# A change to a kernel

A Trainium2 kernel in raw Bass. Each change is traced through the code before it is run; then its result is given, and at the end why.

## The inputs

From the reference program:

~~~python
D_MODEL = 1024
BATCH = 1
SEQ = 256
DEPTH = 2
N_META = 16
N_A_LAYERS = DEPTH // 2
N_B_LAYERS = DEPTH - N_A_LAYERS
CONV_W = 3
N_HEADS = 8
QK_NOPE_DIM = 128
QK_ROPE_DIM = 64
V_DIM = 128
Q_RANK = 384
KV_RANK = 256
ROPE_THETA = 10000.0
Q_BLOCK = 128
N_GROUPS = 8
EXPERTS_PER_GROUP = 8
N_EXPERTS = N_GROUPS * EXPERTS_PER_GROUP
TOP_K_IN_GROUP = 2
D_EXPERT = 256
EXPERT_BLOCK = 128
NORM_EPS = 1e-6
MIX_WIDTH = 2 * D_MODEL
HEAD_DIM = 128
HGRN_WIDTH = MIX_WIDTH // 2
NSA_WIDTH = MIX_WIDTH - HGRN_WIDTH
HGRN_HEADS = HGRN_WIDTH // HEAD_DIM
NSA_HEADS = NSA_WIDTH // HEAD_DIM
NSA_KV_GROUPS = 2
NSA_HEADS_PER_GROUP = NSA_HEADS // NSA_KV_GROUPS
KV_WIDTH = NSA_KV_GROUPS * HEAD_DIM
N_BRANCHES = 3
HGRN_CHUNK = 64
CMP_BLOCK = 32
CMP_STRIDE = 16
SEL_BLOCK = 64
N_SELECT = 16
WINDOW = 512
ROPE_THETA_2 = 500000.0
ROT_DIM = HEAD_DIM // 4
FORCE_SCORE = 1e4
IN_COLS = sum(IN_SPLITS)
_drawn_inputs = setup_inputs
def setup_inputs(seed=0):
    out = dict(first_inputs(seed))
    for name, value in second_inputs(seed + 1).items():
        if name != "x":
            out[name + "_2"] = value
    return out
def setup_inputs(seed=0):
    import zlib
    import numpy as np
    out = dict(_drawn_inputs(seed))
    spreads = {}
    factors = {'kv_norm_g': 6.676,
     'ckv_norm_g': 6.503,
     'cq_norm_g': 8.0,
     'cmp_pos_k_2': 8.0,
     'cmp_b1_k_2': 64.0,
     'cmp_b1_v_2': 8.0}
    for name, (base, spread) in spreads.items():
        noise = np.random.default_rng([zlib.crc32(name.encode()), seed]).standard_normal(out[name].shape)
        drawn = base * np.exp(spread * noise) if base else spread * noise
        out[name] = __import__('jax').numpy.asarray(drawn.astype(out[name].dtype))
    for name, factor in factors.items():
        out[name] = (out[name] * factor).astype(out[name].dtype)
    return out
~~~

## The kernel

This version passes the check below. Parts that the changes do not touch are left out, as marked.

~~~python
from contextlib import ExitStack
import concourse.bass as bass
from concourse import mybir
F32 = mybir.dt.float32
BF16 = mybir.dt.bfloat16
F32R = mybir.dt.float32r
I32 = mybir.dt.int32
U32 = mybir.dt.uint32
ALU = mybir.AluOpType
ACT = mybir.ActivationFunctionType
AX = mybir.AxisListType.X
P = 128
D = 1024
DC = D // P
META = 16
SEQ = 256
T = META + SEQ
TT = 3
TP = TT * P
HEADS = 8
EPS = 1e-6
UNIT = 2048
RING = 6
PAIRS_OF_SLOTS = RING // 2
# ... lines 25 to 27 left out
QUADS = NE // 4
SLOT = 32
ROUNDS = -(-T // SLOT)
QU = 12
MLA_SCALE = 192.0 ** -0.5
NSA_SCALE = 128.0 ** -0.5
MASKED = -1e30
NCMP = 15
LEVELS = (64, 32, 16, 8, 4, 2)
CHUNK = 64
PAIRS = 2 * HEADS
LN_LEAST = 2.0 ** -63
CONV_UNITS = 16
MLA_UNITS = 12
L2_UNITS = 42
FIRST_2 = CONV_UNITS + MLA_UNITS
ARENA = 28272
F_F, F_Q, F_NQ, F_KS, F_KW, F_KC, F_VC, F_HZ, F_NZ = 0, 8, 16, 24, 26, 28, 30, 32, 40
SPLITS = dict(hq=1024, hf=1024, hi=1024, hz=1024, nq=1024, kc=256, vc=256, ks=256, vs=256, kw=256, vw=256, ng=24, nz=1024)
def units_2():
    at, first = 0, {}
    for k, n in SPLITS.items():
        first[k] = at
# ... lines 51 to 57 left out
    return out, first["ng"]
# ... lines 59 to 74 stand in the diff
HGRN_AT = {1: 0, 2: 1, 4: 2, 5: 3}
MAKES = FIRST + [m for job in JOBS for m in job] + BEFORE_HEADS + IN_HEADS
def tiles_2():
    at, out = 0, {}
    for what, n in MAKES:
        at += 2 if what == "unit" else 1
# ... lines 81 to 100 stand in the diff
SMALL = dict(upper=P, mask=P)
VEC = dict(mix0=8, mix1=8, ffn0=8, ffn1=8, convw=24, kvg=8, ckvg=2, cqg=3, fing=8,
           pre0=8, pre1=8, post0=8, post1=8, lbl=16, on0=1, on1=1,
# ... lines 104 to 106 left out
    at, out = 0, {}
# ... lines 108 to 113 left out
VEC_AT, VEC_N = offsets(VEC)
# ... lines 115 to 117 left out
    def next(self, sem, k=1):
        self.seen[sem.name] = self.seen.get(sem.name, 0) + k
        self.eng.wait_ge(sem, self.seen[sem.name])
# ... lines 121 to 123 left out
        self.sem = sem
    def link(self, ins, sem=None):
        sem = sem or self.sem
        ins.then_inc(sem, 1)
        self.next(sem)
def build(nc, h_in, consts_in, vecs_in, dense, experts, out):
    with ExitStack() as ctx:
        def sb(name, shape, dt=F32):
            return ctx.enter_context(nc.sbuf_tensor(name, shape, dt))
        def sem(name):
            return ctx.enter_context(nc.semaphore(name))
        def sb_both(name, shape, split=None):
            with nc.sbuf_tensor(name + "_parts", split or shape, F32R) as parts:
                pass
# ... lines 138 to 166 stand in the diff
            def __call__(self, *shape):
                n = 1
                for k in shape:
                    n *= k
                v = self.of[:, self.at:self.at + n]
                self.at += n
                assert self.at <= ARENA, self.at
                if len(shape) == 2:
                    v = v.rearrange("p (a b) -> p a b", a=shape[0])
                if len(shape) == 3:
                    v = v.rearrange("p (a b c) -> p a b c", a=shape[0], b=shape[1])
                return v
# ... lines 179 to 185 stand in the diff
        dve_chain, act_chain = sem("dve_chain"), sem("act_chain")
        cv_pe, cv_c, cv_y = sem("cv_pe"), sem("cv_c"), sem("cv_y")
        pr_done, pr_add = sem("pr_done"), sem("pr_add")
# ... lines 189 to 192 left out
        route = {n: sem(n) for n in "x_gain lg_done r_root xr_done xr_ready dg_ready exp_done route_ready rank_done iter_ready".split()}
        ml = {n: sem(f"mla_{n}") for n in ("a_done a_copied pj_done pj_copied krot_done kr_ready rot_done q_ready sc_done "
                                           "mx_ready e_done p_ready pt_done pt_copied pv_done o_ready").split()}
        b2 = {n: sem(f"b2_{n}") for n in (
# ... lines 197 to 204 stand in the diff
            if u < RING:
# ... lines 206 to 208 left out
        cv_yt, cv_yh, cv_n, cv_nh = a(DC, T), a(DC, T), a(DC, T), a(DC, T)
# ... lines 210 to 214 left out
        cv_ns, cv_ys = [x_upper, x_lower], [y_hi, y_lo]
# ... lines 216 to 220 left out
        r8 = [a(TT, 8) for _ in range(10)]
# ... lines 222 to 227 stand in the diff
        ml_kn, ml_qn = ml_kv, ml_q
# ... lines 229 to 231 left out
        ml_ckvn, _, ml_cqn, _ = a(2, T), a(2, T), a(3, T), a(3, T)
# ... lines 233 to 251 left out
        ml_os, ml_kvs, ml_qs, ml_ckvs, ml_cqs = [o_hi, o_lo], [kv_hi, kv_lo], [q_hi, q_lo], [c_hi, c_lo], [d_hi, d_lo]
        a = Place()
        b_at_0 = a.at
        b_n, b_p, b_v = a(DC, SEQ), a(48, SEQ), a(6, 2, SEQ)
        over = a.at
        b_g, b_k, b_b, b_ke, b_qe = (a(HEADS, SEQ) for _ in range(5))
# ... lines 258 to 260 left out
        c1_parts = [x[:, HEADS * SEQ:HEADS * SEQ + P] for x in (hT[:, :, :].rearrange("p c t -> p (c t)"), x2_flat)]
        ax = VEC_AT["wr0"][0]
        b_ax = vecs[:, ax:ax + HEADS * P].rearrange("p (h t) -> p h t", h=HEADS)
        a = Place(ax + HEADS * P, vecs)
# ... lines 265 to 272 stand in the diff
        n_kp = [a(32, 2, NCMP), a(32, 2, NCMP)]
# ... lines 274 to 286 left out
        def _(sp):
# ... lines 288 to 291 left out
            for n, x in enumerate(tokens_in):
                sp.dma_start(wide(hT[:, :, :])[:, n * half:n * half + half], h_in[:, n * half:n * half + half]).then_inc(x, 16)
            free = [None] * RING
            n_dense = 0
# ... lines 296 to 309 stand in the diff
                    slot = u if u < RING else u - RING
                    use = (free if u < RING else free_more)[slot]
                    if use:
                        sp.wait_ge(*use)
# ... lines 314 to 355 left out
        def _(pe):
            t = Turns(pe)
            n_unit, n_res, n_tile, n_split = 0, 0, 0, 0
            def mm(o, lhsT, rhs, k, n):
                return pe.matmul(o, lhsT, rhs, start=(k == 0), stop=(k == n - 1))
            def mm3(o, lhsT, rhs, k, n):
                pe.matmul(o, lhsT[0], rhs[0], start=(k == 0), stop=False)
                pe.matmul(o, lhsT[0], rhs[1], start=False, stop=False)
                return pe.matmul(o, lhsT[1], rhs[0], start=False, stop=(k == n - 1))
            def whole_unit(a, b):
                nonlocal n_unit
                (slot, _, count), n_unit = PLAN[n_unit], n_unit + 1
                pe.wait_ge(landed[slot], count)
                return ring[:, slot, 0:a * b].rearrange("p (a b) -> p a b", a=a)
            def unit(a, b, begun=False):
                nonlocal n_unit, n_split
                (slot, _, _), n_unit, n_split = PLAN[n_unit], n_unit + 1, n_split + 1
                pe.wait_ge(w_ready, 2 * n_split - begun)
                return [ring_parts[:, x, 0:a * b].rearrange("p (a b) -> p a b", a=a) for x in (PAIRS_OF_SLOTS + slot, slot)]
# ... lines 375 to 377 left out
            def both(views, *index):
                return [x[(slice(None), *index)] for x in views]
            every = slice(None)
            def norm_sum(sq, n, w, bank):
                for c in range(n):
                    t.next(nrm_sq)
                    m = mm(psum[:, bank, 0:w], C("ones"), sq[:, c, :], c, n)
                m.then_inc(nrm_sum, 1)
            def keep_clock(bank, n):
                for _ in range(n):
                    mm(psum[:, bank, :], C("ones"), consts[:, 0:512], 0, 1)
            def split(n):
                for _ in range(n):
                    t.next(x_lo)
                    yield
# ... lines 393 to 409 left out
            def residual(layer, src):
# ... lines 411 to 415 left out
                for u in range(4):
                    w = unit(8, 256, begun=True)
                    for half in range(2):
                        if n_res >= 2:
                            pe.wait_ge(pr_add, n_res - 1)
# ... lines 421 to 427 stand in the diff
                            logits(layer, 2 * u + half - 2)
                logits(layer, DC - 2)
                logits(layer, DC - 1).then_inc(route["lg_done"], 1)
            def conv():
# ... lines 432 to 434 left out
                for j in range(4):
                    for part in range(3):
                        w = unit(8, 256, begun=True)
                        for half in range(2):
                            n = 6 * j + 2 * part + half
                            if n >= 8:
                                pe.wait_ge(cv_y, 2 * ((n - 8) // 6) + half + 1)
                            for k in range(8):
                                rest(half, k)
# ... lines 444 to 450 stand in the diff
# ... lines 451 to 510 left out
            def mla():
# ... lines 512 to 627 left out
                residual(1, ml_os)
# ... lines 629 to 635 stand in the diff
# ... lines 636 to 638 left out
                def bank(only=None):
# ... lines 640 to 645 left out
                    free = n_tile - (1 if only == 7 else 2)
                    pe.wait_ge(b2["pj_copied"], free)
# ... lines 648 to 665 stand in the diff
                            m = mm3(o, both(b_ns, k, cut), both(w, k, every), k, 8)
                        else:
                            m = mm3(o, both(w, k, cut), both(b_ns, k, every), k, 8)
                    m.then_inc(b2["pj_done"], 1)
                def make(what, n):
# ... lines 671 to 701 left out
                    if what == "crot":
                        o = psum[0:32, bank(), 0:2 * NCMP]
                        pe.wait_ge(b2["pj_copied"], first_tile + MADE["c2", 0])
                        m = mm(o, C("rotn")[0:32, :], wide(n_kc[0:32]), 0, 1)
# ... lines 706 to 715 stand in the diff
# ... lines 716 to 833 left out
# ... lines 834 to 841 stand in the diff
        def _(act):
            t = Chain(act, act_chain)
            def square(o, i):
                act.activation(o, i, ACT.Square).then_inc(nrm_sq, 1)
            def root_table():
                act.activation(eps_root[:, :], eps[:, :], ACT.Sqrt)
            def norm_root(n, w, bank, loaded=False):
                if not loaded:
                    root_table()
                t.next(nrm_sum)
                act.activation(root[:, 0:w], psum[:, bank, 0:w], ACT.Sqrt, scale=1.0 / n, bias=eps[:, :]).then_inc(nrm_root, 1)
# ... lines 853 to 855 left out
            def upper(last):
                while to_split and to_split[0] <= last:
                    slot, _, count = PLAN[to_split.pop(0)]
                    act.wait_ge(landed[slot], count)
                    copy(ring_parts[:, PAIRS_OF_SLOTS + slot, :], ring[:, slot, :]).then_inc(w_hi, 1)
            def upper_chunk(parts, whole, c):
                copy(parts[0][:, c, :], whole[:, c, :]).then_inc(x_hi, 1)
            def conv():
                for c in range(DC):
                    if c % (DC // 2) == 0:
# ... lines 866 to 878 stand in the diff
                        act.wait_ge(cv_pe, 6 * j + 3 + half)
                        if j:
                            act.wait_ge(cv_y, 2 * (j - 1) + half + 1)
# ... lines 882 to 889 left out
            def moe(layer):
# ... lines 891 to 914 left out
                with act.Fori(0, n) as i:
# ... lines 916 to 919 left out
# ... lines 920 to 935 stand in the diff
# ... lines 936 to 989 left out
                for h in range(HEADS):
# ... lines 991 to 1001 left out
                    copy(ml_o[:, h, :], psum[:, 6, 0:T]).then_inc(ml["o_ready"], 1)
                    if h == HEADS - 2:
                        upper(u + 10)
# ... lines 1005 to 1012 stand in the diff
# ... lines 1013 to 1038 left out
                    if what == "crot":
# ... lines 1040 to 1053 stand in the diff
                    land(*m, layer)
                f = wide(b_ke)
                act.wait_ge(b2["pj_copied"], LAYER_TILES * layer + 8)
                act.activation(wide(b_g), f, ACT.Sigmoid)
# ... lines 1058 to 1068 stand in the diff
                    if job < 8:
# ... lines 1070 to 1128 left out
                for c in range(DC):
# ... lines 1130 to 1132 left out
                    copy(b_p[:, c, :], psum[:, c, 0:SEQ]).then_inc(b2["wo_copied"], 1)
                norm_root(D, SEQ, 0)
            conv()
# ... lines 1136 to 1164 stand in the diff
                        t.next(b2["oh_hi"])
# ... lines 1166 to 1206 stand in the diff
                for o, gain, signal, parts in outs:
                    for c in range(n + 1):
                        if c < n:
                            v.scalar_tensor_tensor(o[:, c, 0:w], x[:, c, :], gain[:, c:c + 1], root[:, 0:w], ALU.mult, ALU.mult)\
                             .then_inc(signal, 1)
                        if parts and c:
                            t.next(hi)
                            v.tensor_tensor(parts[1][:, c - 1, :], o[:, c - 1, 0:w], parts[0][:, c - 1, :], ALU.subtract)\
                             .then_inc(lo, 1)
                    t.next(signal, n)
            def tt(o, a, b, op, sem=None):
                t.link(v.tensor_tensor(o, a, b, op), sem)
            def ts(o, a, s1, op1, s2=None, op2=None, sem=None):
                t.link(v.tensor_scalar(o, a, s1, s2, op1, op2) if op2 else v.tensor_scalar(o, a, s1, None, op1), sem)
# ... lines 1221 to 1224 left out
            def rep(a, n):
                return a.unsqueeze(len(a.shape)).to_broadcast([*a.shape, n])
            def rep_mid(a, n):
                return a.unsqueeze(1).to_broadcast([a.shape[0], n, a.shape[1]])
            def residual(layer):
                s = moe_sem[layer]
                gain = V(f"ffn{layer}")
                for c in range(DC):
# ... lines 1233 to 1238 left out
                        v.memset(mo_stw, 0.0).then_inc(s["stw_done"], 1)
# ... lines 1240 to 1256 stand in the diff
                        v.wait_ge(cv_pe, 6 * j + 5 + half)
                        tt(cv_z[:, 2:T + 2], cv_csb[:, half, :], psum[:, (6 * j + 4 + half) % 8, 0:T], ALU.mult)
                        ts(cv_t, cv_z[:, 0:T], cw[:, 0, c:c + 1], ALU.mult)
# ... lines 1260 to 1265 stand in the diff
                if layer == 0:
                    t.next(late_in, 48)
                v.wait_ge(route["lg_done"], layer + 1)
# ... lines 1269 to 1323 left out
                ts(r_n, r_n, float(QUADS), ALU.mult)
# ... lines 1325 to 1330 stand in the diff
                    v.wait_ge(s["st_ready"], i + 1)
# ... lines 1332 to 1346 left out
                v.wait_ge(s["add_done"], n * DC + 1)
# ... lines 1348 to 1353 stand in the diff
                tt(x, x, tmp, ALU.add, sem)
            def mla():
                for st in ml_st:
                    for x in st:
                        v.memset(x, 1.0)
# ... lines 1359 to 1370 stand in the diff
# ... lines 1371 to 1380 left out
                def probs(h):
# ... lines 1382 to 1384 left out
                    for i in range(TT):
# ... lines 1386 to 1391 stand in the diff
                for h in range(HEADS):
                    if h + 1 < HEADS:
# ... lines 1394 to 1399 stand in the diff
# ... lines 1400 to 1406 left out
                tt(b_lb[:, 1], b_lbt[:, 0], b_lbt[:, 1], ALU.add)
# ... lines 1408 to 1431 stand in the diff
                    if job < len(LEVELS):
# ... lines 1433 to 1467 left out
                def positions(kv):
                    landed_by("unit", (U_KC, U_VC)[kv])
                    x = b_p[:, (F_KC, F_VC)[kv]:(F_KC, F_VC)[kv] + 2, :]
                    pos = V(f"pos{'kv'[kv]}{layer}").rearrange("p (l o) -> p l o", l=2)
                    for part in range(2):
                        src = x[:, :, 16 * part:16 * part + 16 * NCMP].rearrange("p g (n l) -> p l g n", l=16)
# ... lines 1474 to 1486 stand in the diff
# ... lines 1487 to 1490 left out
                        if what == "crot":
# ... lines 1492 to 1501 stand in the diff
                            e = b_d[:, part * D:part * D + D].rearrange("p (k n) -> p k n", n=n)
# ... lines 1503 to 1509 stand in the diff
# ... lines 1510 to 1533 left out
                gates = n_gate.rearrange("p i (h b) -> p i h b", b=3)
                tt(n_csum.rearrange("p (i h) -> p i h", i=2), n_csum.rearrange("p (i h) -> p i h", i=2), gates[:, :, :, 0], ALU.mult)
# ... lines 1536 to 1541 stand in the diff
# ... lines 1542 to 1555 left out
                for h in range(HEADS):
# ... lines 1557 to 1568 left out
                    if h + 1 < HEADS:
# ... lines 1570 to 1576 stand in the diff
# ... lines 1577 to 1584 left out
                        v.tensor_tensor(x2[:, c - 1, :], x2[:, c - 1, :], y[:, c - 1, :], ALU.add).then_inc(b2["x_new"], 1)
# ... lines 1586 to 1588 left out
# ... lines 1589 to 1597 stand in the diff
# ... lines 1598 to 1617 left out
    def rotation(half, heads=1):
# ... lines 1619 to 1624 left out
    def tables(theta, dim, at, heads=1):
# ... lines 1626 to 1643 left out
    def unit(a):
        a = rows(a)
        return np.pad(a, ((0, 0), (0, UNIT - a.shape[1])))
# ... lines 1647 to 1660 left out
    vecs = np.concatenate([v[k].reshape(P, n) for k, n in VEC.items()], axis=1)
# ... lines 1662 to 1673 left out
        for what, n in MAKES:
# ... lines 1675 to 1683 left out
    both = np.stack([gate, up], axis=5).transpose(0, 1, 3, 4, 2, 5, 6).reshape(2, QUADS, 8, P, UNIT)
# ... lines 1685 to 1699 left out
~~~

## The check

Each version is built for the chip and then run in the instruction-level simulator with its race detector on. The run must end, and the outputs must be finite and agree with the reference within bounds. A version can fail by a data race, a semaphore race, a deadlock, NaN or inf, wrong values, a read of memory that it has not written, or a refusal by the build. The simulator fills memory that was never written with NaN and refuses most reads of bytes that still belong to an earlier tile. The race detector takes semaphore waits and drains, with what follows from them, as order. Queue order serves between TensorE's matmuls and transposes, except in the row-tile case below; on another engine it does not order a compute instruction's write after an earlier compute instruction's read, whatever the distance. It also counts as data races, when nothing orders them, two engines on one PSUM bank and 32-partition quadrant, reads included; two matmuls from different row tiles of one tiling mode into one bank and quadrant; and two Pool instructions in which different Q7 cores both read or both write the same 16 partitions, the cores being counted from each operand's start partition. A wait on an engine's compute instruction covers its earlier compute instructions. Most reads of SBUF or PSUM bytes last written under another tensor's name are refused, padding included.

## Change 1, to the kernel above

~~~diff
--- before.py
+++ after.py
@@ -59,16 +59,18 @@
 COLUMNS_2, GATE_COLUMN = units_2()
 UNITS_2 = [(kind, to) for _, kind, to in COLUMNS_2]
 U_HF, U_HI, U_KC, U_VC, U_KS, U_KW, U_NQ, U_VS, U_VW, U_NZ, U_HZ = 0, 8, 12, 13, 14, 15, 16, 20, 21, 22, 26
-FIRST = [("unit", u) for u in range(U_KC)]
-JOBS = [[("unit", U_KC), ("unit", U_VC)],
-        [("unit", U_KS)],
-        [("unit", U_KW), ("c1", 0), ("rot", U_KS)],
-        [("unit", U_NQ), ("c1", 1), ("rot", U_KW)],
-        [("unit", U_NQ + 1), ("c1sum", 0), ("c1", 2), ("rot", U_NQ)],
-        [("unit", U_NQ + 2), ("c1", 3), ("rot", U_NQ + 1)],
-        [("unit", U_NQ + 3), ("c1sum", 1), ("rot", U_NQ + 2)],
-        [("unit", U_VS), ("c2", 0), ("c2", 1), ("rot", U_NQ + 3), ("crot", 0)],
-        [("unit", U_VW)]]
+FIRST = [("unit", u) for u in range(U_HI)]
+JOBS = [[("unit", U_HI), ("unit", U_HI + 1)],
+        [("unit", U_KC), ("unit", U_HI + 2)],
+        [("unit", U_VC), ("unit", U_HI + 3)],
+        [("unit", U_KS), ("unit", U_NQ), ("c1", 0)],
+        [("unit", U_NQ + 1), ("c1", 1), ("rot", U_KS), ("rot", U_NQ)],
+        [("unit", U_NQ + 2), ("c1sum", 0), ("c1", 2), ("rot", U_NQ + 1)],
+        [("unit", U_NQ + 3), ("unit", U_KW), ("c1", 3), ("rot", U_NQ + 2)],
+        [("unit", U_VS), ("c1sum", 1), ("rot", U_NQ + 3), ("rot", U_KW)],
+        [("c2", 0), ("c2", 1), ("unit", U_VW), ("crot", 0)]]
+POSITIONS = {2: 0, 3: 1}
+SPLIT_AT = {0: (1, 1), 1: (1, 1), 2: (1, 1), 3: (1, 1), 4: (0, 1), 5: (0, 1), 6: (1, 1), 7: (0, 1)}
 BEFORE_HEADS = [("unit", U_NZ), ("unit", U_HZ)]
 IN_HEADS = [("unit", u) for u in (U_NZ + 1, U_HZ + 1, U_NZ + 2, U_HZ + 2, U_HZ + 3, U_NZ + 3)]
 GATED = {1: (0, 1), 3: (2, 3), 4: (4,), 5: (5,)}
@@ -81,20 +83,16 @@
         out[what, n] = at
     return out, at
 MADE, LAYER_TILES = tiles_2()
-LAST_FETCHED = sum(m[0] in ("unit", "c1") for m in MAKES)
-SPLIT_2 = [m[0] == "unit" and m in FIRST for m in MAKES if m[0] in ("unit", "c1")] + [True] * 8
-def dense_plan():
-    landed, plan, pair, single = [0] * RING, [], 0, 0
-    for split in [True] * (CONV_UNITS + MLA_UNITS) + SPLIT_2 * 2:
-        if split:
-            slot, pair, single = pair, (pair + 1) % PAIRS_OF_SLOTS, 0
-        else:
-            slot = (pair + single // 2) % PAIRS_OF_SLOTS + PAIRS_OF_SLOTS * (single % 2)
-            single = (single + 1) % RING
-        landed[slot] += 16
-        plan.append((slot, split, landed[slot]))
-    return plan
-PLAN = dense_plan()
+def fetched_2():
+    at, out = 0, {}
+    for what, n in MAKES:
+        out[what, n] = at
+        at += what in ("unit", "c1")
+    return out, at
+FETCHED, LAST_FETCHED = fetched_2()
+SPLIT_2 = [m[0] == "unit" for m in MAKES if m[0] in ("unit", "c1")] + [True] * 8
+PLAN = [(n % PAIRS_OF_SLOTS, split, 16 * (n // PAIRS_OF_SLOTS + 1))
+        for n, split in enumerate([True] * (CONV_UNITS + MLA_UNITS) + SPLIT_2 * 2)]
 CONST = dict(ident=128, ones=128, iota=(ROUNDS + 1) * SLOT, rounds=ROUNDS, revidx=8, valid=3,
              stack=2 * NCMP, cmask=2 * NCMP, cvalid=2 * NCMP, reset=SEQ, lev=7 * P,
              cosm=T, sinm=T, rotm=P, cosn=SEQ, sinn=SEQ, rotn=32, cosc=NCMP, sinc=NCMP)
@@ -138,29 +136,30 @@
             return sb(name, shape), parts
         ring, ring_parts = sb_both("ring", [P, RING, UNIT])
         consts = sb("consts", [P, CONST_N])
-        vecs = sb("vecs", [P, VEC_N])
+        vecs, vecs_parts = sb_both("vecs", [P, VEC_N])
         hT = sb("hT", [P, DC, T])
         x2_flat = sb("x2", [P, DC * T])
         x2 = x2_flat[:, 0:DC * SEQ].rearrange("p (c t) -> p c t", c=DC)
         squares = x2_flat[:, :].rearrange("p (c t) -> p c t", c=DC)
         root = sb("root", [P, T])
-        eps = sb("eps", [P, 1])
-        eps_root = sb("eps_root", [P, 1])
+        scalars = sb("scalars", [P, 3 + DC])
+        eps, eps_root, eps_2, g_both = scalars[:, 0:1], scalars[:, 1:2], scalars[:, 2:3], scalars[:, 3:]
         n_iter = sb("n_iter", [P, 2], I32)
         small = {n: sb(f"{n}_bf16", [P, P], BF16) for n in ("ident", "ones", "upper", "mask")}
         chosen = sb("chosen", [P, TT, NE], BF16)
         n_last = sb("n_last", [P, 2], I32)
+        wng_hi = sb("wng_hi", [P, VEC["wng0"]], F32R)
         arena, arena_parts = sb_both("arena", [P, ARENA], [P, (DC + 48 + 12) * SEQ])
-        at_flat, at_parts = sb_both("at", [P, UNIT], [P, DC, SEQ])
+        at_flat = sb("at", [P, UNIT])
         b_at = at_flat[:, :].rearrange("p (k t) -> p k t", k=PAIRS)
         psum = ctx.enter_context(nc.psum_tensor("banks", [P, 8, 512], F32))
         flat = psum[:, :, :].rearrange("p b n -> p (b n)")
         def C(name):
             a, n = CONST_AT[name]
             return consts[:, a:a + n]
-        def V(name):
+        def V(name, of=vecs):
             a, n = VEC_AT[name]
-            return vecs[:, a:a + n]
+            return of[:, a:a + n]
         class Place:
             def __init__(self, at=0, of=None):
                 self.at, self.of = at, arena if of is None else of
@@ -179,7 +178,7 @@
         small_set = sem("small_set")
         eps_set, const_in, late_in = (sem(n) for n in ("eps_set", "const_in", "late_in"))
         tokens_in = [sem("first_tokens_in"), sem("tokens_in")]
-        landed = [sem(f"landed{s}") for s in range(RING)]
+        landed = [sem(f"landed{s}") for s in range(PAIRS_OF_SLOTS)]
         w_hi, w_ready = sem("w_hi"), sem("w_ready")
         x_hi, x_lo = sem("x_hi"), sem("x_lo")
         nrm_sq, nrm_sum, nrm_root, nrm_out = (sem(n) for n in ("nrm_sq", "nrm_sum", "nrm_root", "nrm_out"))
@@ -197,8 +196,8 @@
             "lb_d lb_e pj_done pj_copied ng_done gate_ready sig_done lin_ready ln_done lv_d lv_e lv_kq lv_mm lv_at "
             "av_done o_copied osq osum olog oroot o_h rope_done kp_ready crope_done cs_ready ce_done c1_exp c1_ready z_ready "
             "sc_done mx_ready e_done p_ready pt_done pta_copied ptb_copied pv_done o_n "
-            "wo_done wo_copied x_new n_new oh_hi oh_lo on_hi on_lo at_zero").split()}
-        stored = sem("stored")
+            "wo_done wo_copied x_new n_new oh_hi oh_lo on_hi on_lo at_zero g_hi").split()}
+        stored, both_gains = sem("stored"), sem("both_gains")
         more = ARENA - (QU - RING - 1) * UNIT
         more_slots = arena[:, more:].rearrange("p (s n) -> p s n", n=UNIT)
         def expert_slot(u):
@@ -222,6 +221,8 @@
         r1 = [a(TT) for _ in range(10)]
         r_c, r_gt, r_n, r_t, mo_lg = a(1), a(ROUNDS), a(1), a(TT), a(TT, 72)
         assert a.at <= more
+        a = Place(3 * DC * T)
+        g_squares, root_x = a(DC, P), a(SEQ)
         a = Place()
         ml_o, ml_oh = a(HEADS, T), a(HEADS, T)
         ml_kv, ml_q = a(DC, T), a(DC, T)
@@ -265,8 +266,8 @@
         b_lb, b_lbi, b_lbt, b_bl, n_gate = a(2, 8), a(2, 8), a(2, 8), a(8), a(2, 24)
         assert a.at <= VEC_N
         a = Place(b_at_0, arena_parts)
-        _, p_parts, v_parts = a(DC, SEQ), a(48, SEQ), a(12, SEQ)
-        b_ns = [p_parts[:, F_F:F_F + DC, :], at_parts[:, :, :]]
+        n_parts, p_parts, v_parts = a(DC, SEQ), a(48, SEQ), a(12, SEQ)
+        b_ns = [p_parts[:, F_F:F_F + DC, :], n_parts]
         b_ohs = [p_parts[:, F_Q:F_Q + HEADS, :], p_parts[:, F_HZ:F_HZ + HEADS, :]]
         b_ons = [v_parts[:, 0:HEADS, :], p_parts[:, F_NZ:F_NZ + HEADS, :]]
         a = Place(over)
@@ -296,14 +297,12 @@
             def load_dense(*uses):
                 nonlocal n_dense
                 for use in uses:
-                    slot, split, _ = PLAN[n_dense]
-                    taken = (slot, PAIRS_OF_SLOTS + slot) if split else (slot,)
-                    if free[taken[-1]]:
-                        sp.wait_ge(*free[taken[-1]])
+                    slot = PLAN[n_dense][0]
+                    if free[PAIRS_OF_SLOTS + slot]:
+                        sp.wait_ge(*free[PAIRS_OF_SLOTS + slot])
                     sp.dma_start(ring[:, slot, :], dense[n_dense]).then_inc(landed[slot], 16)
                     n_dense += 1
-                    for x in taken:
-                        free[x] = use
+                    free[slot] = free[PAIRS_OF_SLOTS + slot] = use
             free_more = [None] * (QU - RING)
             def experts_first(layer, units):
                 for u in units:
@@ -421,7 +420,7 @@
                         for k in range(8):
                             rest(half, k)
                             next(ready, None)
-                            m = mm3(psum[:, 6 + n_res % 2, 0:T], both(w, k, slice(half * P, half * P + P)), both(src, k, every), k, 8)
+                            m = mm3(psum[:, 4 + n_res % 2, 0:T], both(w, k, slice(half * P, half * P + P)), both(src, k, every), k, 8)
                         m.then_inc(pr_done, 1)
                         n_res += 1
                         if 2 * u + half >= 2:
@@ -444,7 +443,7 @@
                                 next(ready, None)
                                 m = mm3(psum[:, n % 8, 0:T], both(w, k, slice(half * P, half * P + P)), both(cv_ns, k, every), k, 8)
                             m.then_inc(cv_pe, 1)
-                t.next(cv_y, 8)
+                t.next(cv_c, 8)
                 residual(0, cv_ys)
             def moe(layer):
                 s = moe_sem[layer]
@@ -629,7 +628,8 @@
             def layer2(layer):
                 nonlocal n_tile
                 first_tile = n_tile
-                norm_sum(b_qe, DC, SEQ, 7)
+                if layer:
+                    norm_sum(b_qe, DC, SEQ, 7)
                 fresh = [True] * DC
                 w = None
                 def normed_2(k):
@@ -648,18 +648,11 @@
                     return only
                 def tile(u, half, only=None):
                     nonlocal w
-                    split = ("unit", u) in FIRST
                     if half == 0:
-                        w = unit(8, 256, begun=True) if split else whole_unit(8, 256)
+                        w = unit(8, 256, begun=True)
                     o = psum[:, bank(only), 0:SEQ]
                     cut = slice(half * P, half * P + P)
                     for k in range(8):
-                        if not split:
-                            if UNITS_2[u][0] == "v":
-                                m = mm(o, b_n[:, k, cut], w[:, k, :], k, 8)
-                            else:
-                                m = mm(o, w[:, k, cut], b_n[:, k, :], k, 8)
-                            continue
                         rest(half, k)
                         normed_2(k)
                         if UNITS_2[u][0] == "v":
@@ -706,10 +699,11 @@
                     m.then_inc(b2["pj_done"], 1)
                 for m in FIRST[:4]:
                     make(*m)
-                wng = V(f"wng{layer}").rearrange("p (k n) -> p k n", k=8)
+                wng = [x.rearrange("p (k n) -> p k n", k=8) for x in (wng_hi[:, :], V(f"wng{layer}", vecs_parts))]
+                pe.wait_ge(b2["g_hi"], 2 * layer + 2)
                 for i in range(2):
                     for k in range(8):
-                        m = mm(psum[:, 4, i * 24:i * 24 + 24], b_n[:, k, i * P:i * P + P], wng[:, k, :], k, 8)
+                        m = mm3(psum[:, 4, i * 24:i * 24 + 24], both(b_ns, k, slice(i * P, i * P + P)), both(wng, k, every), k, 8)
                 m.then_inc(b2["ng_done"], 1)
                 for m in FIRST[4:]:
                     make(*m)
@@ -834,8 +828,14 @@
             moe(0)
             mla()
             moe(1)
-            norm_sum(squares[:, :, 0:SEQ], DC, SEQ, 0)
-            keep_clock(2, 4)
+            pe.wait_ge(both_gains, 1)
+            for c in range(DC):
+                t.next(nrm_sq)
+                m = mm(psum[:, 2, 0:SEQ], g_squares[:, c, :], squares[:, c, 0:SEQ], c, DC)
+            m.then_inc(nrm_sum, 1)
+            for c in range(DC):
+                m = mm(psum[:, 5, 0:SEQ], C("ones"), squares[:, c, 0:SEQ], c, DC)
+            m.then_inc(nrm_sum, 1)
             layer2(0)
             layer2(1)
         @block.scalar
@@ -866,13 +866,14 @@
                         t.next(tokens_in[c // (DC // 2)], 16)
                     square(squares[:, c, :], hT[:, c, :])
                 t.next(eps_set)
+                upper(0)
                 root_table()
-                upper(0)
                 norm_root(D, T, 7, loaded=True)
                 upper(1)
                 for c in range(DC):
                     t.next(nrm_out)
                     upper_chunk(cv_ns, cv_n, c)
+                upper(2)
                 for j in range(4):
                     upper(3 * j + 3)
                     for half in range(2):
@@ -920,16 +921,16 @@
                     copy(mo_sw[:, :], psum[:, 2, 0:TP]).then_inc(s["sw_ready"], 1)
                     act.wait_ge(s["used"], i * QU + 10)
                     copy(mo_y[:, 0:512], psum[:, 4, :]).then_inc(s["ya_ready"], 1)
+                upper(after + 1)
                 for c in range(DC):
                     act.wait_ge(s["add_done"], n * DC + (c + 2))
                     if layer:
                         square(squares[:, c, 0:SEQ], hT[:, c, META:T])
                     else:
                         square(squares[:, c, :], hT[:, c, :])
+                root_table()
             def mla():
-                upper(CONV_UNITS)
-                norm_root(D, T, 5)
-                upper(CONV_UNITS + 1)
+                norm_root(D, T, 5, loaded=True)
                 for parts, whole in ((ml_kvs, ml_kv), (ml_qs, ml_q)):
                     for c in range(DC):
                         t.next(nrm_out)
@@ -1005,8 +1006,8 @@
             n_tile = 0
             def land(what, n, layer, halves=(0, 1), only=None):
                 nonlocal n_tile
-                if (what, n) in FIRST and 0 in halves:
-                    upper(FIRST_2 + L2_UNITS * layer + min(n + 2, len(FIRST) - 1))
+                if what in ("unit", "c1") and 0 in halves:
+                    upper(FIRST_2 + L2_UNITS * layer + FETCHED[what, n] + 2)
                 for half in halves if what == "unit" else (0,):
                     b = (n_tile - LAYER_TILES * layer) % 4 if only is None else only
                     t.next(b2["pj_done"])
@@ -1040,14 +1041,17 @@
                         m = copy(wide(n_crt[0:32]), psum[0:32, b, 0:2 * NCMP])
                     m.then_inc(b2["pj_copied"], 1)
             def layer2(layer):
-                for c in range(DC):
-                    t.next(b2["x_new"])
-                    square(b_qe[:, c, :], x2[:, c, :])
-                norm_root(D, SEQ, 7)
+                if layer:
+                    for c in range(DC):
+                        act.wait_ge(b2["x_new"], DC + c + 1)
+                        square(b_qe[:, c, :], x2[:, c, :])
+                    norm_root(D, SEQ, 7)
                 for c in range(DC):
                     t.next(b2["n_new"])
                     copy(b_ns[0][:, c, :], b_n[:, c, :]).then_inc(x_hi, 1)
                 if layer == 0:
+                    t.next(nrm_sum)
+                    act.activation(root_x, psum[:, 5, 0:SEQ], ACT.Sqrt, scale=1.0 / D, bias=eps[:, :]).then_inc(nrm_root, 1)
                     t.next(b2["lb_d"])
                     act.activation(wide(b_lbt), wide(b_lbt), ACT.Exp).then_inc(b2["lb_e"], 1)
                 for m in FIRST[:4]:
@@ -1058,11 +1062,11 @@
                 act.activation(wide(b_k), f, ACT.Sigmoid, scale=-1.0).then_inc(b2["sig_done"], 1)
                 t.next(b2["ng_done"])
                 act.activation(wide(n_gate), psum[:, 4, 0:48], ACT.Sigmoid).then_inc(b2["gate_ready"], 1)
-                for m in FIRST[4:8]:
+                for m in FIRST[4:6]:
                     land(*m, layer)
                 t.next(b2["lin_ready"])
                 act.activation(wide(b_g), wide(b_g), ACT.Ln).then_inc(b2["ln_done"], 1)
-                for m in FIRST[8:]:
+                for m in FIRST[6:]:
                     land(*m, layer)
                 half_d = [b_d[:, part * D:part * D + D] for part in range(2)]
                 for job in range(9):
@@ -1136,29 +1140,27 @@
             moe(0)
             mla()
             moe(1)
-            upper(FIRST_2)
-            norm_root(D, SEQ, 0)
-            upper(FIRST_2 + 1)
+            t.next(nrm_sum)
+            act.activation(root[:, 0:SEQ], psum[:, 2, 0:SEQ], ACT.Sqrt, scale=1.0 / D, bias=eps_2[:, :]).then_inc(nrm_root, 1)
             layer2(0)
             layer2(1)
         @block.gpsimd
         def _(gp):
             t = Turns(gp)
-            n_unit = 0
             def lower(lo, whole, hi):
                 return gp.tensor_tensor(lo, whole, hi, ALU.subtract)
-            def split_unit():
-                nonlocal n_unit
-                while not PLAN[n_unit][1]:
-                    n_unit += 1
-                slot, n_unit = PLAN[n_unit][0], n_unit + 1
-                t.next(w_hi)
-                for at in (slice(0, UNIT // 2), slice(UNIT // 2, UNIT)):
-                    lower(ring_parts[:, slot, at], ring[:, slot, at], ring_parts[:, PAIRS_OF_SLOTS + slot, at]).then_inc(w_ready, 1)
             def layer2(layer):
-                for _ in FIRST:
-                    split_unit()
-                gp.wait_ge(b2["pj_done"], LAYER_TILES * layer + 2 * len(FIRST))
+                if layer:
+                    gp.wait_ge(b2["ng_done"], layer)
+                else:
+                    t.next(b2["n_new"], DC)
+                gates, hi = V(f"wng{layer}"), wng_hi[:, :]
+                gp.tensor_copy(hi, gates).then_inc(b2["g_hi"], 1)
+                t.next(b2["g_hi"])
+                lower(V(f"wng{layer}", vecs_parts), gates, hi).then_inc(b2["g_hi"], 1)
+                t.next(b2["g_hi"])
+                if layer:
+                    gp.wait_ge(b2["av_done"], layer)
                 gp.memset(wide(b_at), 0.0).then_inc(b2["at_zero"], 1)
                 for h in range(HEADS):
                     if h in HGRN_AT:
@@ -1166,41 +1168,35 @@
                         at = slice(2 * HGRN_AT[h], 2 * HGRN_AT[h] + 2)
                         lower(b_ohs[1][:, at, :], b_p[:, F_HZ + at.start:F_HZ + at.stop, :], b_ohs[0][:, at, :])\
                             .then_inc(b2["oh_lo"], 1)
-                    if h >= HEADS - 2:
-                        split_unit()
                     t.next(b2["on_hi"])
                     lower(b_ons[1][:, h, :], b_p[:, F_NZ + h, :], b_ons[0][:, h, :]).then_inc(b2["on_lo"], 1)
-                for _ in range(6):
-                    split_unit()
             def split_chunks(parts, whole, chunks, done=None):
                 for c in chunks:
                     t.next(done or x_hi)
                     lower(parts[1][:, c, :], whole[:, c, :], parts[0][:, c, :]).then_inc(x_lo, 1)
-            def units(n):
-                for _ in range(n):
-                    split_unit()
-            units(2)
             t.next(const_in, 32)
             t.next(late_in, 48)
             for n, x in small.items():
                 at = SMALL_AT.get(n, (0,))[0]
                 gp.tensor_copy(x[:, :], whole_small[:, at:at + P] if n in SMALL else C(n)).then_inc(small_set, 1)
             t.next(x_hi, DC)
-            units(3)
-            for j in range(3):
-                units(3 if j < 2 else 2)
-                split_chunks(cv_ys, cv_yt, (2 * j, 2 * j + 1))
-            split_chunks(cv_ys, cv_yt, (DC - 2, DC - 1))
-            units(3)
-            units(9)
-            for first, end in ((0, 2), (2, HEADS - 1), (HEADS - 1, HEADS)):
-                split_chunks(ml_os, ml_o, range(first, end), ml["o_ready"])
-                units(1)
+            split_chunks(cv_ys, cv_yt, range(DC))
+            split_chunks(ml_os, ml_o, range(HEADS), ml["o_ready"])
             layer2(0)
             layer2(1)
         @block.vector
         def _(v):
             t = Chain(v, dve_chain)
+            to_split = [n for n, (_, split, _) in enumerate(PLAN) if split]
+            n_split = 0
+            def lower_units(last):
+                nonlocal n_split
+                while n_split < len(to_split) and to_split[n_split] <= last:
+                    slot, n_split = PLAN[to_split[n_split]][0], n_split + 1
+                    v.wait_ge(w_hi, n_split)
+                    for at in (slice(0, UNIT // 2), slice(UNIT // 2, UNIT)):
+                        v.tensor_tensor(ring_parts[:, slot, at], ring[:, slot, at], ring_parts[:, PAIRS_OF_SLOTS + slot, at],
+                                        ALU.subtract).then_inc(w_ready, 1)
             def norm(x, n, w, outs, hi=x_hi, lo=x_lo):
                 t.next(nrm_root)
                 t.link(v.reciprocal(root[:, 0:w], root[:, 0:w]))
@@ -1240,17 +1236,23 @@
                     if c == 2:
                         v.memset(mo_y[:, 0:512], 0.0).then_inc(s["ya_ready"], 1)
                         v.memset(mo_y[:, 512:1024], 0.0).then_inc(s["yd_ready"], 1)
-                    tt(hT[:, c, :], hT[:, c, :], psum[:, 6 + c % 2, 0:T], ALU.add, pr_add)
+                    tt(hT[:, c, :], hT[:, c, :], psum[:, 4 + c % 2, 0:T], ALU.add, pr_add)
                     v.tensor_scalar(mo_n[:, c, 0:T], hT[:, c, :], gain[:, c:c + 1], None, ALU.mult).then_inc(route["x_gain"], 1)
+                    if c == 3:
+                        lower_units((CONV_UNITS, FIRST_2)[layer] - 1)
             def conv():
+                v.memset(eps_2[:, :], EPS * EPS)
                 t.link(v.memset(eps[:, :], EPS), eps_set)
                 t.link(v.memset(cv_z[:, 0:2], 0.0))
                 for x in tokens_in:
                     t.next(x, 16)
                 t.next(const_in, 32)
+                lower_units(0)
                 norm(hT[:, :, :], DC, T, [(cv_n, V("mix0"), nrm_out, cv_ns)])
+                lower_units(2)
                 cw = V("convw").rearrange("p (k c) -> p k c", k=3)
                 for j in range(4):
+                    lower_units(3 * j + 3)
                     for half in range(2):
                         c = 2 * j + half
                         t.next(cv_c)
@@ -1260,6 +1262,7 @@
                         for k in range(1, 3):
                             stt(cv_t, cv_z[:, k:T + k], cw[:, k, c:c + 1], cv_t, ALU.mult, ALU.add)
                         tt(cv_yt[:, c, :], cv_t, psum[:, (6 * j + half) % 8, 0:T], ALU.mult, cv_y)
+                    lower_units(min(3 * j + 5, CONV_UNITS - 2))
                 residual(0)
             def moe(layer):
                 s = moe_sem[layer]
@@ -1325,6 +1328,12 @@
                 ts(r_c, r_n, -1.0, ALU.add)
                 t.link(v.tensor_copy(n_last[:, layer:layer + 1], r_c))
                 t.link(v.tensor_copy(n_iter[:, layer:layer + 1], r_n), route["iter_ready"])
+                if layer:
+                    v.wait_ge(route["xr_done"], layer + 1)
+                    tt(g_both[:, :], V("fing"), V("fing"), ALU.mult)
+                    ts(g_both[:, :], g_both[:, :], EPS, ALU.add)
+                    t.link(v.tensor_copy(g_squares, rep(g_both[:, :], P)), both_gains)
+                    tt(g_both[:, :], V("fing"), V("pre0"), ALU.mult)
                 v.wait_ge(route["iter_ready"], layer + 1)
                 n = v.value_load(n_iter[0:1, layer:layer + 1], min_val=QUADS, max_val=QUADS * ROUNDS)
                 with v.Fori(0, n) as i:
@@ -1348,6 +1357,7 @@
                 for c in range(DC):
                     add(n, c)
                 v.wait_ge(s["add_done"], n * DC + (DC + 1))
+                lower_units((CONV_UNITS, FIRST_2)[layer] + 1)
             def rope(x, rot, cos, sin, tmp, sem=None):
                 tt(tmp, rot, sin, ALU.mult)
                 tt(x, x, cos, ALU.mult)
@@ -1359,12 +1369,16 @@
                 t.link(v.memset(ml_krz, 0.0))
                 t.next(x_hi, DC)
                 norm(hT[:, :, :], DC, T, [(ml_kv, V("kvg"), nrm_out, ml_kvs), (ml_q, V("mix1"), nrm_out, ml_qs)])
+                lower_units(CONV_UNITS + 3)
                 norm(ml_ckv, 2, T, [(ml_ckvn, V("ckvg"), nrm_out, ml_ckvs)])
+                lower_units(CONV_UNITS + 4)
                 t.next(ml["krot_done"])
                 rope(ml_kr, psum[:, 6, 0:T], C("cosm"), C("sinm"), ml_rt[:, 0, :])
                 t.link(v.tensor_copy(ml_krz[0:64, 0, :], ml_kr[0:64, :]))
                 t.link(v.tensor_copy(ml_krz[64:P, 1, :], ml_kr[64:P, :]), ml["kr_ready"])
+                lower_units(CONV_UNITS + 5)
                 norm(ml_cq, 3, T, [(ml_cqn, V("cqg"), nrm_out, ml_cqs)])
+                lower_units(CONV_UNITS + 6)
                 t.next(ml["rot_done"])
                 for x in (slice(0, 2), slice(2, 4)):
                     rope(ml_qr[:, x], psum[:, 4 + x.start:4 + x.stop, 0:T], rep_mid(C("cosm"), 2), rep_mid(C("sinm"), 2),
@@ -1386,6 +1400,7 @@
                         n, keys, at = min(P, T - i * P), min(T, i * P + P), (0, P, 3 * P)[i]
                         m = v.tensor_scalar(e[0:n, at:at + keys], e[0:n, at:at + keys], total[0:n, i:i + 1], None, ALU.mult)
                     t.link(m, ml["p_ready"])
+                lower_units(CONV_UNITS + 7)
                 maxima(0)
                 maxima(1)
                 probs(0)
@@ -1394,6 +1409,9 @@
                         probs(h + 1)
                     if h + 2 < HEADS:
                         maxima(h + 2)
+                    if h in (2, 4):
+                        lower_units(CONV_UNITS + 7 + h // 2)
+                lower_units(FIRST_2 - 2)
                 residual(1)
             def bounds():
                 lg = V("lbl").rearrange("p (l c) -> p l c", l=2)
@@ -1408,24 +1426,51 @@
                 tt(b_lb[:, 1], b_lb[:, 1], b_lbt[:, 0], ALU.subtract)
                 ts(b_lb, b_lb, 0.0, ALU.max)
                 ts(b_lbi, b_lb, -1.0, ALU.mult, 1.0, ALU.add)
+            def both_norms():
+                h = hT[:, :, META:T]
+                t.next(nrm_root)
+                t.link(v.reciprocal(root[:, 0:SEQ], root[:, 0:SEQ]))
+                for c in range(DC + 1):
+                    if c < DC:
+                        v.scalar_tensor_tensor(b_n[:, c, :], h[:, c, :], g_both[:, c:c + 1], root[:, 0:SEQ], ALU.mult, ALU.mult)\
+                         .then_inc(b2["n_new"], 1)
+                    if c:
+                        t.next(x_hi)
+                        v.tensor_tensor(b_ns[1][:, c - 1, :], b_n[:, c - 1, :], b_ns[0][:, c - 1, :], ALU.subtract).then_inc(x_lo, 1)
+                t.next(b2["n_new"], DC)
+                t.next(nrm_root)
+                t.link(v.reciprocal(root_x, root_x))
+                for c in range(DC):
+                    m = v.scalar_tensor_tensor(x2[:, c, :], h[:, c, :], V("fing")[:, c:c + 1], root_x, ALU.mult, ALU.mult)
+                m.then_inc(b2["x_new"], DC)
+                t.next(b2["x_new"], DC)
+                for x in c1_parts:
+                    t.link(v.memset(x, 0.0))
             def layer2(layer):
                 made = LAYER_TILES * layer
                 def landed_by(what, n):
                     v.wait_ge(b2["pj_copied"], made + MADE[what, n])
-                norm(x2, DC, SEQ, [(b_n, V(f"pre{layer}"), b2["n_new"], b_ns)])
+                at = FIRST_2 + L2_UNITS * layer
+                if layer:
+                    norm(x2, DC, SEQ, [(b_n, V(f"pre{layer}"), b2["n_new"], b_ns)])
+                else:
+                    both_norms()
                 if layer == 0:
                     bounds()
+                lower_units(at + 4)
                 t.next(b2["sig_done"])
                 tt(b_g, b_g, rep(b_lbi[:, layer], SEQ), ALU.mult)
                 tt(b_g, b_g, rep(b_lb[:, layer], SEQ), ALU.add)
                 ts(b_g, b_g, LN_LEAST, ALU.max, sem=b2["lin_ready"])
                 tt(b_k, b_k, rep(b_lbi[:, layer], SEQ), ALU.mult)
+                lower_units(at + 6)
                 t.next(b2["ln_done"])
                 for h in range(HEADS):
                     m = v.tensor_tensor_scan(b_b[:, h, :], C("reset"), b_g[:, h, :], 0.0, ALU.mult, ALU.add)
                 t.link(m)
                 q = b_p[:, F_Q:F_Q + HEADS, :]
-                landed_by("unit", 7)
+                n_low = at + FETCHED["unit", U_HI]
+                lower_units(n_low)
                 masks = C("lev").rearrange("p (j t) -> p j t", j=7).bitcast(U32)
                 def decay(job, part):
                     b, d = wide(b_b[:, 4 * part:4 * part + 4, :]), b_d[:, part * D:part * D + D]
@@ -1474,13 +1519,13 @@
                         at = pos[:, part].unsqueeze(2).unsqueeze(3).to_broadcast([P, 16, 2, NCMP])
                         m = v.tensor_tensor(n_kp[kv][:, 16 * part:16 * part + 16], src, at, ALU.add)
                     t.link(m, b2["kp_ready"])
-                for job in range(9):
-                    if job < 8:
-                        decay(job, 0)
-                        decay(job, 1)
-                    if job in (1, 2):
-                        positions(job - 1)
-                    for what, n in JOBS[job - 1] if job else []:
+                def lower_next(n):
+                    nonlocal n_low
+                    for _ in range(n):
+                        n_low = next(x for x in to_split if x > n_low)
+                        lower_units(n_low)
+                def finish(makes):
+                    for what, n in makes:
                         if what == "rot":
                             rope_unit(n)
                         if what == "c1sum":
@@ -1492,10 +1537,20 @@
                             landed_by("crot", 0)
                             rope(n_kc[0:32], n_crt[0:32], rep_mid(C("cosc")[0:32, :], 2), rep_mid(C("sinc")[0:32, :], 2),
                                  n_crt[0:32], b2["crope_done"])
+                for job in range(9):
+                    if job < 8:
+                        decay(job, 0)
+                        decay(job, 1)
+                        lower_next(SPLIT_AT[job][0])
+                    if job in POSITIONS:
+                        positions(POSITIONS[job])
                     if job:
+                        finish(JOBS[job - 1])
                         gather(job - 1)
                     if job < 8:
                         n = (LEVELS + (P, SEQ))[job]
+                        if job == 0:
+                            landed_by("unit", U_HI - 1)
                         for part in range(2):
                             t.next(b2["lv_e"])
                             hs = slice(4 * part, 4 * part + 4)
@@ -1503,7 +1558,11 @@
                             ke, qe, k_, q_ = (wide(x[:, hs, :]).rearrange("p (k n) -> p k n", n=n) for x in (b_ke, b_qe, b_k, q))
                             v.tensor_tensor(ke[:, :, 0:n // 2], k_[:, :, 0:n // 2], e[:, :, 0:n // 2], ALU.mult)
                             tt(qe[:, :, n // 2:n], q_[:, :, n // 2:n], e[:, :, n // 2:n], ALU.mult, b2["lv_kq"])
+                        lower_next(SPLIT_AT[job][1])
+                lower_next(1)
+                finish(JOBS[8])
                 gather(8)
+                lower_next(1)
                 def maxima(h):
                     mx, least, _ = n_st[h % 2]
                     t.next(b2["sc_done"])
@@ -1536,6 +1595,7 @@
                 tt(each, each, rep(n_csum, NCMP), ALU.mult)
                 t.next(b2["o_copied"])
                 tt(b_d, wide(b_ke), wide(b_ke), ALU.mult, b2["osq"])
+                lower_next(1)
                 maxima(1)
                 def gated(u):
                     v.wait_ge(b2["z_ready"], 8 * layer + (BEFORE_HEADS + IN_HEADS).index(("unit", u)) + 1)
@@ -1570,7 +1630,9 @@
                         probs(h + 1)
                     if h + 2 < HEADS:
                         maxima(h + 2)
+                    lower_next(1)
                     output(h)
+                lower_units(at + LAST_FETCHED + 7 + (2 if layer == 0 else 0))
                 t.next(b2["wo_copied"], DC)
                 y = b_p[:, 0:DC, :]
                 t.next(nrm_root)
@@ -1589,9 +1651,6 @@
             moe(0)
             mla()
             moe(1)
-            norm(hT[:, :, META:T], DC, SEQ, [(x2, V("fing"), b2["x_new"], None)])
-            for x in c1_parts:
-                t.link(v.memset(x, 0.0))
             layer2(0)
             layer2(1)
 def constants():
~~~

### Trace

1. Hunks in order.
   - Job tables: `FIRST` shrinks to 8 units, and the HI units move into `JOBS`. `POSITIONS` and `SPLIT_AT` are new.
   - `PLAN`: raw units take slots 0..2 and upper parts take 3..5. Every dense unit is split; only `c1` is not.
   - Tensors: `scalars`, `wng_hi` and `vecs_parts` appear. `at_parts` goes, and `b_ns[1]` becomes `n_parts`.
   - Semaphores: three `landed`, plus `g_hi` and `both_gains`.
   - `g_squares` and `root_x` are placed at arena 6528.
   - `load_dense` waits on `free[3+slot]`.
   - Residual banks go from 6/7 to 4/5, and PE waits `cv_c` in place of `cv_y`.
   - Layer-2 gates use `mm3`. Two sums go to banks 2 and 5, the first of them weighted.
   - ACT: `upper` calls move. Pool: unit splitting goes and gate splitting comes. DVE: `lower_units`, `lower_next` and `both_norms`.

2. Counts. Units per layer: 8 in `FIRST`, 14 in `JOBS`, 2 and 6 later, which makes 30. With 4 `c1` and 8 output units the sum is 42 = `L2_UNITS`. The rots are KS, NQ..NQ+3 and KW, six as before. Fetch indices: HI 8, 9; KC 10; HI+2 11; VC 12; HI+3 13; KS 14; NQ 15; c1 16; NQ+1 17; c1 18; NQ+2 19; c1 20; NQ+3 21; KW 22; c1 23; VS 24; VW 25; then 26..33 and output 34..41.

3. Can a ring slot be overwritten early? Unit n lands in n%3. SP waits `free[PAIRS_OF_SLOTS + slot]`, which, within a run of dense loads, is the PE use of unit n-3. That use waited `w_ready`, so DVE's in-place lower part and ACT's upper part precede it. A `c1` unit sets both entries of `free`. DVE waits `w_hi` before overwriting the raw slot ACT read. Ordered.

4. Do the layer-2 waits form a cycle? ACT raises unit X+2 at the landing of X. DVE lowers to at+4 before `sig_done`, and PE needs 0..3 there. Lowering to at+6 follows `lin_ready`, and ACT raises 6 at the landing of 4, before it waits `lin_ready`. Unit 8 is raised at the landing of 6, after `ln_done`, which ACT itself issues.
   Job 0 lowers 9 (raised at 7), then, after `lv_kq` is out, 10 (raised at 8, in job 0). Job 3 lowers 15 and, skipping c1, 17 (raised at 15). Job 6 lowers 22 (raised at c1 20 of job 5) and 24. Job 7 lowers 25, then 26 and 27 follow. Each job's landings use units already lowered. No cycle there.

5. Heads: DVE lowers 28 before `maxima(1)`, then 29..36, one per head before `output(h)`. Unit 35 is raised at the landing of 33. Unit 36 at h=7 needs an ACT `upper` in lines left out. The end of layer 0 lowers relative units 42 and 43, likewise depending on an unseen ACT call. Neither can be closed or followed; no visible line makes a cycle.

6. Conv and MLA units. `upper(0)` and `upper(1)`, then `upper(2)`, match `lower_units(0)` and `(2)`. At j=0, unit 3 needs only the PE use of unit 0. In the residual, DVE lowers unit 15 after c=3, while c=4, 5 use unit 14, already lowered. After the MoE, `upper(after + 1)` precedes the squares, and DVE lowers the first two units after its adds. The definition of `after` is left out.

7. Residual banks 4 and 5: who read them last? Conv tiles 20 and 21 sit there (part 1, j=3). ACT reads them and signals `cv_c`, and PE waits 8. Earlier DVE reads of tiles 12 and 13 are covered by the `cv_y` waits for n=20 and 21. The y operands still wait `x_lo`. For layer 1, n_res=8 waits `pr_add` 7, the layer-0 residual's last read of bank 4. The logits' banks and the attention's use of 4 and 5 are left out.

8. Does `b_ns[1]` on top of `b_n` lose data? ACT copies `b_n[c]` and signals `x_hi`; DVE then subtracts in place into `n_parts`. A later read under the name `arena` would be refused. The readers were the `whole` branch of `tile`, now gone, and the gates, now `both(b_ns, ...)`. Printed code has no other reader. `b_ns[0]`, at `b_p` 0..7, must now live until unit 33; the printed write there is the `wo_copied` copy, after the output matmuls.

9. Gates. Pool writes `wng_hi`, waits `g_hi`, writes `vecs_parts` and signals 2. PE waits `2 * layer + 2`. In layer 1 the overwrite of `wng_hi` waits `ng_done` 1, which covers PE's earlier reads; Pool's own read is behind its second `g_hi` wait. `b_at` is cleared in layer 1 after Pool has seen all `on_hi` of layer 0 and `av_done`. Closed.

10. Joint norm. y = x·g/sqrt(m+e), so the second norm's divisor gives x·g·pre/sqrt(mean(x²(g²+e))+e²). The code has `g_squares` = g²+EPS, scale 1/D and `eps_2` = EPS², the same formula. `eps_2` is set ahead of the `eps_set` increment, which covers it. `g_both` is rewritten only after `both_gains` has been waited on.

11. Memory for it. `g_squares` is 6528..7552 and `root_x` ends at 7808. Both lie in `b_p` chunks 17..22, which NQ fills from job 3, long after. In MoE the bytes' earlier owner is in left-out lines; DVE waits `xr_done` first. Bank 5's last MoE reads precede the last `add_done`, and the square of c=7 waits for 9, all of the adds. Bank 2's `mo_sw` copies precede ACT's squares. Bank 2 is rewritten by tile 2 only after `x_lo`, downstream of its root. `x2` overwrites `squares` after the second `nrm_root`, behind both sums. The `c1_parts` memsets follow waits on `n_new` and `x_new`, so the reads of `hT` chunk 7 are complete.

12. `m.then_inc(b2["x_new"], DC)` raises a compute semaphore by 8. The Trainium skill's overview lists compute semaphores as stepping by 1. Would the build refuse 8? It shows no refusal message, and arithmetic with 8 is right: layer 0's end adds 8 more, and ACT waits `DC + c + 1`, 9..16. This stays open as a risk.

13. Space. Growth is `wng_hi`, 768 bytes, plus about 40 for `scalars`. Printed tensors sum to about 202.7 KB (decimal) without `vecs`. The full total cannot be formed, as the `VEC` table is partly hidden.

14. Weighing. No printed line yields a fault. Open points are the build's view of the step of 8, the unseen `upper` calls for units 36, 42 and 43, and hidden bank users. The riskiest new access is the in-place split over `b_n`, closed by `t.next(x_hi)` and by the gates' move to `b_ns`. The forecast is a pass, with deadlock the likeliest alternative.

Verdict before the run: it passes the check (chance of passing: 70 in 100).

### Result

The version passed the check. It also gave the right result on a Trainium2 chip.

## Why change 1 passed

A near version deadlocked:

~~~text
DeadlockException: Deadlock detected!
simulate(): machine quiescent with 37 timeline(s) still parked — deadlock:
  core 0 I-10686: parked on SemWait { wait: SyncWait { sync_type: semaphore, id: 109, ant_name: Some("w_hi"), wait_mode: sem_ge_imm, wait_value: Some(31), wait_reg: None }, receive_overhead_ns: 7 }
  core 0 I-3055: parked on SemWait { wait: SyncWait { sync_type: semaphore, id: 110, ant_name: Some("w_ready"), wait_mode: sem_ge_imm, wait_value: Some(61), wait_reg: None }, receive_overhead_ns: 12 }
[cut]
~~~

From that version to this one:

~~~diff
--- before.py
+++ after.py
@@ -1456,7 +1456,7 @@
                 else:
                     both_norms()
-                lower_units(at + 4)
                 if layer == 0:
                     bounds()
+                lower_units(at + 4)
                 t.next(b2["sig_done"])
                 tt(b_g, b_g, rep(b_lbi[:, layer], SEQ), ALU.mult)
~~~

The easiest place to break is the start of `layer2(0)`. Splitting moved from Pool to DVE, so DVE's own order now matters. Before layer 2, ACT has raised only its first two units, through `upper(after + 1)`. It raises relative unit 2 (`FIRST_2` + 2 = 30, the 31st split unit) in `land` of unit 0. That comes after `t.next(b2["lb_d"])`, which DVE answers inside `bounds()`; the increment itself is in its left-out lines.

The passing code runs `bounds()` first and only then `lower_units(at + 4)`. DVE can therefore block on `w_hi` while ACT moves on.

The near version put `lower_units(at + 4)` ahead of `bounds()`. Its message fits: one timeline is parked on `w_hi` 31, likely DVE in `v.wait_ge(w_hi, n_split)`. Another is parked on `w_ready` 61 = 2·31 − 1, likely PE in `unit(8, 256, begun=True)`. ACT's park on `lb_d` falls in the cut part, so it is likely. The rule comes from the code and the message: an engine must not wait on a peer's signal before issuing what that peer awaits ahead of that signal.

The trace in hindsight. The forecast was right. Step 4 decided it but closed with "No cycle there" without setting `lower_units(at + 4)` against `bounds()` and ACT's `lb_d` wait. The conclusion holds, but the riskiest order went unchecked, and step 14 named the `b_n` split instead. Its landing counts recount correctly.

Step 13, "about 202.7 KB", is false. With `wng_hi` counted and 64 experts, the printed tensors without `vecs` give 203,500 bytes; 202.7 KB leaves out the 768 of `wng_hi`.

The result settles the doubts of step 5 (units 36, 42, 43), step 7 (hidden users of banks 4 and 5) and step 12: `then_inc(b2["x_new"], DC)` was accepted and worked on the chip. Steps 5, 6, 7, 11 and 13 rested partly on left-out lines.

To carry over. When a producer's work moves onto another engine's in-order stream, check at each new wait that this engine has already issued every signal its peer needs before raising the awaited semaphore, layer-specific branches such as `bounds()` included.
